# A change to a kernel

A Trainium2 kernel in raw Bass. Each change is traced through the code before it is run; then its result is given, and at the end why.

## The inputs

From the reference program:

~~~python
D_MODEL = 1024
BATCH = 1
SEQ = 256
DEPTH = 4
N_MIXERS = 3
HEAD_DIM = 64
N_HEADS = 12
MIX_WIDTH = N_HEADS * HEAD_DIM
N_MEM = 256
N_MEM_HEADS = 4
MEM_WIDTH = N_MEM_HEADS * HEAD_DIM
ROPE_DIM = HEAD_DIM // 4
ROPE_THETA = 500000.0
POS_OFFSET_RANGE = 8192
IDX_HEADS = 8
IDX_DIM = 64
TOPK_MAX = 256
QBLOCK_A = 64
DIL_PAIRS = ((128, 1), (512, 4), (2048, 16))
B_GROUP_HEADS = 4
B_V_DIM = MIX_WIDTH // B_GROUP_HEADS
MOBA_BLOCK = 256
MOBA_TOPK = 3
QBLOCK_C = 16
D_FF = -(-8 * D_MODEL // (3 * 256)) * 256
ALPHA = (2 * DEPTH) ** 0.25
BETA = (8 * DEPTH) ** -0.25
LN_EPS = 1e-5
WIDTH_A = 3 * MIX_WIDTH + IDX_HEADS * IDX_DIM + IDX_HEADS + IDX_DIM + MEM_WIDTH
WIDTH_BC = 3 * MIX_WIDTH + MEM_WIDTH
DEPTH_2 = 2
CHUNK = 64
D_MIX = D_MODEL
D_RET = D_MIX // 2
D_SB = D_MIX - D_RET
RET_HEADS = 4
RET_HEAD_DIM = D_RET // RET_HEADS
SB_HEADS = 8
SB_HEAD_DIM = D_SB // SB_HEADS
Q_BLOCK = 128
ROPE_BASE = 10000.0
EPS = 1e-6
ADA_SCALE = 0.2
D_IN = sum(SPLIT_SIZES)
def setup_inputs(seed=0):
    out = dict(first_inputs(seed))
    for name, value in second_inputs(seed + 1).items():
        if name != "x":
            out[name + "_2"] = value
    return out
def setup_inputs(seed=0):
    import zlib
    import numpy as np
    out = dict(_drawn_inputs(seed))
    spreads = {}
    factors = {'mem_ln_g': 8.0,
     'mem_ln_b': 8.0,
     'idx_kn_g': 8.0,
     'idx_kn_b': 8.0,
     'norm_g_2': 8.0,
     'b_ada_2': 3.584,
     'final_g_2': 2.796}
    for name, (base, spread) in spreads.items():
        noise = np.random.default_rng([zlib.crc32(name.encode()), seed]).standard_normal(out[name].shape)
        drawn = base * np.exp(spread * noise) if base else spread * noise
        out[name] = __import__('jax').numpy.asarray(drawn.astype(out[name].dtype))
    for name, factor in factors.items():
        out[name] = (out[name] * factor).astype(out[name].dtype)
    return out
~~~

## The kernel

This version passes the check below. Parts that the changes do not touch are left out, as marked.

~~~python
from collections import namedtuple
from contextlib import ExitStack
import numpy as np
import concourse.bass as bass
from concourse import mybir
F32 = mybir.dt.float32
F32R = mybir.dt.float32r
BF16 = mybir.dt.bfloat16
I32 = mybir.dt.int32
ALU = mybir.AluOpType
ACT = mybir.ActivationFunctionType
AX = mybir.AxisListType
P = 128
D = 1024
SEQ = 256
RB = SEQ // P
KC = D // P
KINDS = "ABCA"
LAST = len(KINDS) - 1
HD = 64
NH = 12
MIX = NH * HD
MEM_H = 4
MEMW = MEM_H * HD
IDX_H = 8
IDX_W = IDX_H * HD
# ... lines 27 to 29 left out
DIL = 3
DIL_H = 4
DIL_V = MIX // DIL_H
D_FF = 2816
FF_STEP = 256
FF_STEPS = D_FF // FF_STEP
# ... lines 36 to 39 left out
RET_H, RET_D = 4, 128
SB_H, SB_D = 8, 64
EPS_2 = 1e-6
ROPE_BASE = 10000.0
TW = 2048
BLK = 512
RAW = 3
# ... lines 47 to 53 stand in the diff
    def __init__(self, sem):
        self.sem, self.count, self.value = sem, 0, {}
    def hit(self, key=None, by=1):
        self.count += by
        if key is not None:
            self.value[key] = self.count
        return self.sem
    def at(self, key):
        return self.sem, self.value.get(key, -1)
    def now(self):
        return self.sem, self.count
class Ring:
    def __init__(self, sems, places):
        self.sems, self.places, self.uses = sems, places, 0
    def take(self):
        self.uses += 1
        return self.uses - 1
    def place(self, use):
        return self.places[use % len(self.places)]
    def sem(self, use):
        return self.sems[use % len(self.places)]
    def free(self, use):
        return self.sem(use), use // len(self.places)
    def out(self, use):
        return self.sem(use), use // len(self.places) + 1
# ... lines 79 to 81 left out
    def wait_ge(self, sem, value):
        assert value >= 0
        if self.seen.get(sem.num, 0) < value:
            self.e.wait_ge(sem, value)
            self.seen[sem.num] = value
# ... lines 87 to 93 left out
    def wait_ge(self, sem, value):
        pass
# ... lines 96 to 108 left out
class Plan:
    def __init__(self, gemm, wide, tr):
        self.gemms, self.wide, self.tr = gemm, wide, tr
        self.steps, self.tiles, self.ending = [], [], []
        self.owed, self.given_back, self.rounded, self.used, self.oldest = RING, 0, 0, {}, 0
        self.last, self.xt_uses, self.xt_last, self.before, self.gens = {}, {}, {}, {}, []
        self.blocks, self.ring_of, self.turns, self.units, self.unit_of = {}, {}, {}, {}, []
# ... lines 116 to 120 left out
    def add(self, what, job=None):
        self.steps.append((what, job))
# ... lines 123 to 126 left out
        for _ in range(self.rounded):
            self.add("low")
        self.rounded = 0
    def split(self):
        self.low()
        if self.owed:
            self.owed -= 1
            self.high()
        self.owed, self.given_back = self.owed + self.given_back, 0
    def tile(self, *what):
        self.tiles.append(Tile(*what))
        return len(self.tiles) - 1
    def xt(self, gen, rb, groups=(0, 1)):
        if gen not in self.gens and gen[0] != "mem":
# ... lines 141 to 146 left out
    def gemm(self, t, rb, half, gen, ring, use, kind="block", prompt=False, part=None):
        if part == 0:
            self.add("gemm", Gemm(t, rb, half, gen, ring, use, kind, part))
            return
        for r in range(RB) if kind in BOTH else (rb,):
            self.xt_last[gen, r] = t, rb
        self.last[t] = rb
        self.add("gemm", Gemm(t, rb, half, gen, ring, use, kind, part))
        self.used[t] = self.used.get(t, 0) + 1
        while self.used.get(self.oldest) == RB or self.oldest < t and self.tiles[self.oldest].name == "w_ada_2":
            back = self.tiles[self.oldest].name != "w_ada_2"
            self.given_back, self.owed = self.given_back + (back and not prompt), self.owed + (back and prompt)
            self.oldest += 1
    def step_background(self):
        if self.background and next(self.background[0], self) is self:
            self.background.pop(0)
    def beside(self, *generators):
        self.background[:] = [self.abreast(*self.background, *generators)]
# ... lines 165 to 167 left out
    def on(self):
        self.step_background()
        self.split()
# ... lines 171 to 174 left out
    def block(self, name, layer, cols, gen, then, what="half", late=None):
        uses = [self.gemms.take() for _ in range(RB)]
        for half in range(2):
# ... lines 178 to 189 left out
        uses = [self.gemms.take() for _ in range(2)]
        for half in range(2):
            t = self.tile(name, layer, cols, "half", 4 * half)
# ... lines 193 to 197 left out
    def group(self, blocks, gen, after, prompt=False, more=None):
        t = [[self.tile(name, layer, cols, what, 4 * half) for name, layer, cols, what, _ in blocks]
             for half in range(2)]
        t_more = self.tile(*more[:4], 0) if more else None
        uses_more = []
        for rb in range(RB):
# ... lines 204 to 218 left out
        for rb in range(RB):
# ... lines 220 to 222 left out
    def evacuate(self, where, silu=False, by=("act", "dve")):
        def then(rb, use, tile, ring="gemm"):
            self.blocks[where, rb] = use
            self.ring_of[where] = ring
            self.add("evac", Evac(where, rb, use, tile, silu, by[rb], ring))
        return then
    def turn(self, what, layer, rb, chunks, by):
        use = self.tr.take()
# ... lines 231 to 245 left out
        left = list(generators)
# ... lines 247 to 259 left out
    def memory_norm(self):
        for rb in range(RB):
            self.add("mem_stats", rb)
            self.add("gain", ("mem", rb))
            yield
            self.add("bias", ("mem", rb))
            yield
# ... lines 267 to 286 stand in the diff
                self.xt(("mem",), rb, (g,))
            self.on()
        return then
    def ada_tile(self):
        layer, c, half = self.ada_left.pop(0)
# ... lines 292 to 303 left out
        for rb in range(RB):
            self.add("ki_stats", (layer, rb))
        for rb in range(RB):
            self.add("rope", ("qi", layer, rb))
        yield
        for rb in range(RB):
            self.add("ki_norm", (layer, rb))
        yield
        for rb in range(RB):
            self.turn("qi", layer, rb, range(4), "act")
        yield
        for rb in range(RB):
            self.turn("ki", layer, rb, range(1), "act")
        yield
        for rb in range(RB):
# ... lines 319 to 328 left out
    def turn_heads(self, layer, what, rb, steps=1):
        self.add("rope", (what, layer, rb))
        for _ in range(steps):
# ... lines 332 to 335 left out
        for rb in range(RB):
# ... lines 337 to 340 left out
        pieces = nk // P * (1 if kind == "dil" else len(heads))
# ... lines 342 to 368 left out
        gen, out = ("ff", layer), ("ln2", layer)
# ... lines 370 to 373 left out
                self.add("gate", Ff(layer, step, rb, use, tile))
# ... lines 375 to 378 left out
        def down(step, t, rb, prompt=False, part=None):
# ... lines 380 to 410 left out
        for rb in range(RB):
# ... lines 412 to 453 left out
    def first_layer(self, layer):
        kind, gen, a, mix = KINDS[layer], ("in", layer), KINDS[:layer].count("A"), ("mix", layer)
        w_in = {"A": "w_in_a", "B": "w_in_b", "C": "w_in_c"}[kind]
        at = a if kind == "A" else 0
# ... lines 458 to 462 left out
        def proj(c):
            by = ("act", "act" if kind == "A" and c < 3 else "dve")
# ... lines 465 to 467 left out
        qi = (w_in, at, 3 * MIX, "half", self.evacuate(("qi", layer)))
        def queries(rb):
            def then():
# ... lines 471 to 486 stand in the diff
                uses_more.append(self.wide.take())
                for half in range(2):
                    self.gemm(halves[half], rb, half, gen, "gemm", use, prompt=True)
# ... lines 490 to 498 stand in the diff
                    self.beside(self.indexer_work(layer))
                self.on()
                self.gemm(t_more, rb, 0, gen, "wide", uses_more[rb], prompt=True)
                self.on()
            self.second_half(more, gen, uses_more)
        if layer == 0:
            self.block(w_in, at, 3 * MIX, gen, qi[-1])
            project(0)
            self.add("rope_tables")
            self.add("small")
# ... lines 509 to 515 stand in the diff
            first_columns(proj(0))
            project(1)
        else:
# ... lines 519 to 522 left out
        self.out_and_forward(layer)
    def attention(self, layer, gen, keys, values, tail):
        kind, mix = KINDS[layer], ("mix", layer)
# ... lines 526 to 532 stand in the diff
            self.beside(units)
            self.step_background()
        def keys_turned(rb):
            def then():
                self.beside(self.turn_heads(layer, "k", rb, 2 if kind == "A" and rb == 0 else 1))
                self.step_background() if late else self.on()
# ... lines 539 to 568 stand in the diff
        mix = ("mix", layer)
        key = ("ln1", layer)
        def sums(h):
            def then(rb, use, tile):
                job = Residual(key, rb, h, tile, "gemm", use, True)
# ... lines 574 to 644 left out
        units = [self.stick_breaking(layer, n) for n in range(SB_H // 2)]
# ... lines 646 to 649 left out
    def headed(self, units, steps):
        if steps:
            next(units[0])
            units[0] = self.begun(units[0])
        for _ in range(steps):
            yield
        yield from self.pipelined(units)
# ... lines 657 to 661 left out
        gen, mix = ("sin", layer), ("sout", layer)
# ... lines 663 to 687 left out
        first = [rotations(0), rows] if layer == 0 else [rows_rotations, self.on]
# ... lines 689 to 691 left out
        self.beside(self.pipelined([self.retention(layer, h) for h in range(RET_H)]))
        for c, what in ((4, "sq"), (5, "sk")):
# ... lines 694 to 717 left out
                late.append(Gated(layer, rb, h, tile, "gemm", use))
# ... lines 719 to 757 left out
        for layer in range(len(KINDS)):
            self.first_layer(layer)
        for layer in range(DEPTH_2):
# ... lines 761 to 765 left out
        self.place = {t: g for g, t in enumerate(self.places)}
        steps, highs, lows, done = [], iter(self.places), iter(self.places), 0
        for what, job in self.steps:
# ... lines 769 to 781 left out
def products(e, dst, a_hi, a_lo, b_hi, b_lo, first, last):
    e.matmul(dst, a_hi, b_hi, start=first, stop=False)
    e.matmul(dst, a_hi, b_lo, start=False, stop=False)
    return e.matmul(dst, a_lo, b_hi, start=False, stop=last)
# ... lines 786 to 794 left out
def accumulate(e, pieces, work, nk):
    banks = [pieces[n][0] for n, *_ in work]
    for i, (n, left, right, cols) in enumerate(work):
        dst = pieces[n][1] if cols is None else pieces[n][1][:, nk - cols:nk]
        m = e.matmul(dst, left, right, start=banks[i] not in banks[:i], stop=banks[i] not in banks[i + 1:])
    return m
def unit_keys(j):
# ... lines 802 to 811 stand in the diff
        if part in (6, 7):
            for use in plan.turns["rq" if part == 6 else "rk", layer]:
                engine.wait_ge(*K.turned.at(use))
        elif part == 3:
            engine.wait_ge(*K.turned.at(plan.rets[layer, RET_H - 1].out))
    if where == ("tail", 2):
        engine.wait_ge(*K.mods_stored[0].at(0))
    if where[0] == "sq" and where[1] == 0:
        engine.wait_ge(*K.multiplied.at((plan.down_tile[LAST, FF_STEPS - 1], 1)))
def tensor_program(pe, K):
    e, plan, psum = pe.e, K.plan, K.psum
    def xt(j):
        stage, rb, g = j.gen[0], j.rb, j.g
# ... lines 825 to 829 left out
        elif stage in ("in", "ff"):
# ... lines 831 to 850 left out
        for _ in range(count):
            e.matmul(psum[:, K.wide.place(0), :], K.zeros[:, 0:P], K.zeros[:, :], start=True, stop=True)
    def gemm(j):
        s, rb = plan.place[j.tile] % RING, j.rb
        hi, lo = K.w_hi[:, s, :], K.w_lo[:, s, :]
        pe.wait_ge(*K.halved(j.tile))
        if j.kind == "down":
            first, last = j.half == 0, j.half == FF_STEPS - 1
            if first:
                pe.wait_ge(*K.wide.free(j.use))
            pe.wait_ge(*K.tr.out(plan.ff_turn[j.gen[1], j.half]))
            parts = (0, 1) if j.part is None else (j.part,)
            for h, c in ((h, c) for h in range(2) for c in parts):
                left = [v[:, c, rb * P:rb * P + P] for v in (K.ht_hi[j.half % 4], K.ht_lo[j.half % 4])]
                w = c * D + h * BLK
                m = products(e, psum[:, K.wide.place(j.use) + h, :], left[0], left[1], hi[:, w:w + BLK],
# ... lines 867 to 899 stand in the diff
        rb, layer = j.rb, j.layer
        pe.wait_ge(*K.tr.free(j.use))
        if j.what in ("q", "k", "qi"):
# ... lines 903 to 911 left out
    def dots(j):
        nk = (j.rb + 1) * P
        for what in ("qi", "ki"):
# ... lines 915 to 921 left out
    def scores(j):
        rb, nk = j.rb, unit_keys(j)
        for use in plan.turns["q", j.layer] + plan.turns["k", j.layer]:
            pe.wait_ge(*K.tr.out(use))
        pe.wait_ge(*K.wide.free(j.wide))
        pe.wait_ge(*K.ld_masks.at(0))
# ... lines 928 to 936 stand in the diff
            h = j.heads[0]
            work = [(g, head_cols(K.qt, g * DIL_H + h, rb * P, P), head_cols(K.kt, g * DIL_H + h, 0, nk), None)
# ... lines 939 to 949 left out
    def turn_prob(j):
        nk, slot = unit_keys(j), j.prob % 2
        pieces = [(n, kb) for n in range(1 if j.kind == "dil" else len(j.heads)) for kb in range(nk // P)]
        for g, use in enumerate(j.turns):
# ... lines 954 to 962 left out
    def weigh(j):
        nk, slot, to = unit_keys(j), j.prob % 2, K.tr.place(j.out)
        pe.wait_ge(*K.tr.free(j.out))
        for use in j.turns:
            pe.wait_ge(*K.tr.out(use))
        for n, h in enumerate(j.heads):
            for kb in range(nk // P):
                if j.kind == "mem":
                    c0, w, rows = MEMW + h * HD, HD, K.kv
                else:
                    w, rows = DIL_V if j.kind == "dil" else HD, K.proj
                    c0 = 2 * MIX + h * w
# ... lines 975 to 983 stand in the diff
        layer, step = j
        use = plan.ff_turn[j]
        pe.wait_ge(*K.tr.free(use))
        for rb in range(RB):
            pe.wait_ge(*K.gemms.out(plan.up_use[layer, step, rb]))
# ... lines 989 to 1001 left out
        for use in plan.turns["rq", j.layer] + plan.turns["rk", j.layer]:
# ... lines 1003 to 1008 left out
        h, s, to = j.h, K.ret_s[j.h % 2], K.tr.place(j.out)
        pe.wait_ge(*K.tr.free(j.out))
        pe.wait_ge(*K.wide.out(j.wide))
        for kb in range(RB):
# ... lines 1013 to 1020 left out
        for what in ("sq", "sk"):
# ... lines 1022 to 1033 left out
        on = dict(start=False, skip_group_check=True)
# ... lines 1035 to 1043 left out
        to, weight = K.tr.place(j.out), K.sb_weight[j.pair % 2]
        pe.wait_ge(*K.tr.free(j.out))
        pe.wait_ge(*K.wide.out(j.wide))
        for kb in range(RB):
# ... lines 1048 to 1056 left out
    pieces = {"idle": idle, "xt": xt, "gemm": gemm, "turn": turn, "dots": dots, "scores": scores, "turn_prob": turn_prob,
              "weigh": weigh, "turn_h": turn_h, "ada": ada, "ret_scores": ret_scores,
              "ret_weigh": ret_weigh, "sb_scores": sb_scores, "sb_later": sb_later, "sb_weigh": sb_weigh}
    for what, job in plan.steps:
        if what in pieces:
            pieces[what](job)
def scalar_program(act, K):
    e, plan, psum = act.e, K.plan, K.psum
# ... lines 1065 to 1078 left out
        hi = K.mt_hi if j.gen[0] == "mem" else K.xt_hi
        before = plan.before.get(j.gen)
# ... lines 1081 to 1086 left out
    def rope_tables(_):
# ... lines 1088 to 1090 left out
    def constants(_):
        act.wait_ge(*K.ld_c.at(0))
        e.activation(K.col[:, :], K.col[:, :], ACT.Silu).then_inc(K.cond_silu.hit(0), 1)
    def evac(j):
        if j.by != "act":
# ... lines 1096 to 1103 stand in the diff
        act.wait_ge(*K.turned.at(j.use))
        v = psum[:, K.tr.place(j.use), 0:len(j.chunks) * P]
        if len(j.chunks) > 1:
            v = v.rearrange("p (c s) -> p c s", s=P)
        e.activation(K.turn_to(j), v, ACT.Copy, scale=K.turn_scale(j.what)).then_inc(K.tr.sem(j.use), 1)
# ... lines 1109 to 1125 left out
        nk, slot, joint = unit_keys(j), j.prob % 2, j.kind == "dil"
# ... lines 1127 to 1129 left out
        pieces = score_pieces(K, j.wide, DIL if joint else n_exp, nk, joint)
# ... lines 1131 to 1143 left out
        for g, use in enumerate(j.turns):
# ... lines 1145 to 1157 left out
        layer, step = j
        use = plan.ff_turn[j]
# ... lines 1160 to 1170 left out
        layer, rb = j
# ... lines 1172 to 1191 left out
        e.activation(buf, buf, ACT.Exp, scale=-1.0).then_inc(K.softened.hit(), 1)
        act.wait_ge(*K.softened.now())
        e.activation(buf, buf, ACT.Ln, bias=1.0).then_inc(K.softened.hit((j.layer, j.pair)), 1)
    def sb_halves(j):
        act.wait_ge(*K.kept.at((j.layer, j.pair)))
        if j.pair >= 2:
            act.wait_ge(*K.later_added.at((j.layer, j.pair - 2)))
        e.activation(K.keep_hi[j.pair % 2], K.sb_buf[j.pair % 2],
                     ACT.Copy).then_inc(K.keep_high.hit((j.layer, j.pair)), 1)
    def sb_later(j):
        z = psum[:, K.wide.place(j.wide):K.wide.place(j.wide) + 2, 0:384]
        act.wait_ge(*K.later_added.at((j.layer, j.pair)))
        if j.pair >= 2:
            act.wait_ge(*K.turned.at(plan.sticks[j.layer, j.pair - 2].out))
        e.activation(K.sb_weight[j.pair % 2], z, ACT.Exp).then_inc(K.wide.sem(j.wide), 1)
# ... lines 1207 to 1214 stand in the diff
        if what in pieces:
            pieces[what](job)
    act.wait_ge(*K.stored.now())
def vector_program(v, K):
    e, plan, psum = v.e, K.plan, K.psum
    halves = [slice(h * BLK, h * BLK + BLK) for h in range(2)]
    e.memset(K.zeros[:, :], 0.0).then_inc(K.zeroed.hit(0), 1)
# ... lines 1222 to 1252 left out
        hi, lo = (K.mt_hi, K.mt_lo) if j.gen[0] == "mem" else (K.xt_hi, K.xt_lo)
        at = (slice(None), slice(4 * j.g, 4 * j.g + 4), slice(j.rb * P, j.rb * P + P))
# ... lines 1255 to 1269 left out
        for rb in range(RB):
            e.tensor_scalar(K.ang[:, rb, :], K.inv[:, :], K.pos[:, rb:rb + 1], None,
                            ALU.mult).then_inc(K.stepped.hit(), 1)
        ang, turn, cos = K.ang[:, :, :], K.turns[:, :, :], K.rope_c[:, :, :]
# ... lines 1274 to 1277 left out
        for part in parts:
# ... lines 1279 to 1304 left out
        bank = source.place(j.use) + (j.h if j.key[0] == "ln2" else 0)
# ... lines 1306 to 1317 left out
        key, rb = j
        aggregate(rb, 2, 0, key)
    def gain(j):
        key, rb = j
        at = int(key == "mem")
        rows = K.mem_rows if key == "mem" else K.x
# ... lines 1324 to 1329 left out
    def bias(j):
        key, rb = j
        at = int(key == "mem")
        rows = K.mem_rows if key == "mem" else K.x
        v.wait_ge(*K.ld_bias.at(key))
        v.wait_ge(*K.inverse_root.at((key, rb)))
        for h in range(2):
            row = rows[:, rb, halves[h]]
            v.wait_ge(*K.gained.at((key, rb, h)))
            e.scalar_tensor_tensor(out=row, in0=row, scalar=K.rstd[:, rb, at:at + 1],
                                   in1=K.par[:, D + h * BLK:D + h * BLK + BLK],
                                   op0=ALU.mult, op1=ALU.add).then_inc(K.biased.hit((key, rb, h)), 1)
    def evac(j):
        if j.by != "dve":
# ... lines 1344 to 1351 stand in the diff
        x1, x2 = rows[:, :, 0:half], rows[:, :, half:2 * half]
        both = rows[:, :, 0:2 * half].rearrange("p h (n d) -> p h n d", d=half)
        v.wait_ge(*K.stepped.now())
        v.wait_ge(*K.roped.now())
        v.wait_ge(*K.rotated.now())
        e.tensor_tensor(t[0], both, c, ALU.mult).then_inc(K.stepped.hit(), 1)
        e.tensor_tensor(t[1], both, s, ALU.mult).then_inc(K.stepped.hit(), 1)
# ... lines 1359 to 1361 left out
    def rope(j):
        what, layer, rb = j
# ... lines 1364 to 1369 left out
        rows = K.turn_source(what, rb, layer)[:, 0:heads * HD].rearrange("p (h d) -> p h d", d=HD)
        rotary(rows, heads, ROPE_HALF, K.rope_c[:, rb, :], K.rope_s[:, rb, :],
               [K.rope_t[:, k, 0:2 * heads * ROPE_HALF] for k in range(2)], K.roped, j)
    def turn(j):
        if j.by != "dve":
            return
        dst, n = K.turn_to(j), len(j.chunks) * P
        v.wait_ge(*K.turned.at(j.use))
        e.tensor_scalar(dst, psum[:, K.tr.place(j.use), 0:n].rearrange("p (c s) -> p c s", s=P), K.turn_scale(j.what),
# ... lines 1379 to 1393 stand in the diff
        layer, rb = j
        a, at = KINDS[:layer].count("A"), IDX_W + IDX_H
        ki, ki2 = K.idx[:, rb, at:at + HD], K.idx[:, rb, at + HD:at + 2 * HD]
        v.wait_ge(*K.ld_kn[2 * a].at(0))
        v.wait_ge(*K.ld_kn[2 * a + 1].at(0))
        v.wait_ge(*K.variance.at((("ki", layer), rb)))
        e.scalar_tensor_tensor(out=ki, in0=ki, scalar=K.agg[:, rb, 0, 0:1], in1=K.kn_par[:, 2 * a, :],
                               op0=ALU.subtract, op1=ALU.mult).then_inc(K.stepped.hit(), 1)
# ... lines 1402 to 1410 left out
        rb, nk = j.rb, (j.rb + 1) * P
# ... lines 1412 to 1640 left out
def gpsimd_program(pool, K):
# ... lines 1642 to 1656 left out
    def load_norm(key):
# ... lines 1658 to 1662 left out
        e.dma_start(K.par[:, 0:D], rows(g)).then_inc(K.ld_gain.hit(key, 16), 16)
        e.dma_start(K.par[:, D:2 * D], rows(b)).then_inc(K.ld_bias.hit(key, 16), 16)
    def constants(_):
# ... lines 1666 to 1673 stand in the diff
        pool.wait_ge(*K.tr.out(plan.units[layer - 1, 1][-1].out))
        e.dma_start(K.kv[:, :, :], K.kv_outside[layer - 1]).then_inc(K.ld_kv.hit(layer, 16), 16)
    def power(key, rb, at, n):
# ... lines 1677 to 1753 left out
class Kernel:
    def __init__(self, nc, ctx, T, out):
# ... lines 1756 to 1760 left out
        def signal(name):
            s = Signal(semaphore(name))
            self.signals.append(s)
            return s
# ... lines 1765 to 1771 left out
        with ExitStack() as scope:
            scope.enter_context(nc.sbuf_tensor("below_memt", [P, 4096], F32))
            self.mt_hi = scope.enter_context(nc.sbuf_tensor("memt_high", [P, KC, SEQ], F32R))
            self.mt_lo = scope.enter_context(nc.sbuf_tensor("memt_low", [P, KC, SEQ], F32R))
        with ExitStack() as scope:
            scope.enter_context(nc.sbuf_tensor("below_ht", [P, 2048], F32))
            ht_hi = scope.enter_context(nc.sbuf_tensor("ht_high", [P, 4, 2, SEQ], F32R))
            ht_lo = scope.enter_context(nc.sbuf_tensor("ht_low", [P, 4, 2, SEQ], F32R))
        self.ht_hi, self.ht_lo = [[t[:, n, :, :] for n in range(4)] for t in (ht_hi, ht_lo)]
        with ExitStack() as scope:
            scope.enter_context(nc.sbuf_tensor("below_ada", [P, 12288], F32))
# ... lines 1783 to 1785 left out
        with ExitStack() as scope:
            scope.enter_context(nc.sbuf_tensor("below_keep_high", [P, 2048], F32))
            keep_hi = scope.enter_context(nc.sbuf_tensor("keep_high", [P, 2, 2, 384], F32R))
        with ExitStack() as scope:
            scope.enter_context(nc.sbuf_tensor("below_keep_low", [P, 8704], F32))
            keep_lo = scope.enter_context(nc.sbuf_tensor("keep_low", [P, 2, 2, 384], F32R))
        self.keep_hi, self.keep_lo = [[t[:, n, :, :] for n in range(2)] for t in (keep_hi, keep_lo)]
        arena = sb("arena", [P, 10240])
# ... lines 1794 to 1797 left out
        self.mixed = self.proj[:, :, 0:D]
        self.mem_rows = work[:, 0:2048].rearrange("p (r c) -> p r c", r=RB)
        kv_later = [arena[:, 1024:2048].rearrange("p (r c) -> p r c", r=RB),
# ... lines 1801 to 1807 stand in the diff
        self.kit = arena[:, 9728:9984]
        ff = [arena[:, BLK * n:BLK * n + BLK] for n in range(14)]
# ... lines 1810 to 1863 left out
        self.kv_outside, self.mods_outside = T["kv_outside"], T["mods_outside"]
        self.psum = ctx.enter_context(nc.psum_tensor("psum", [P, 8, BLK], F32))
        self.gemms = Ring([semaphore(f"product_{n}_out") for n in range(2)], (0, 1))
# ... lines 1867 to 1873 stand in the diff
        self.ld_x = [signal(f"ld_x{rb}") for rb in range(RB)]
        self.ld_mem = [signal(f"ld_mem{rb}") for rb in range(RB)]
# ... lines 1876 to 1899 left out
        self.ret_gated, self.sb_gated, self.gated = signal("ret_gated"), signal("sb_gated"), signal("gated")
        self.softened, self.kept, self.later_added = signal("softened"), signal("kept"), signal("later_added")
        self.keep_high, self.keep_low, self.tri_made = signal("keep_high"), signal("keep_low"), signal("tri_made")
# ... lines 1903 to 1932 stand in the diff
        w = TW // PIECES[t]
        return [slice(n * w, n * w + w) for n in range(PIECES[t])]
    def ring(self, name):
        return self.gemms if name == "gemm" else self.wide
    def made(self, where, n):
        return self.ring(self.plan.ring_of.get(where, "gemm")).out(self.plan.blocks[where, n])
    def turn_source(self, what, rb, layer):
        if what in ("qi", "ki"):
            return self.idx[:, rb, 0:IDX_W] if what == "qi" else self.idx[:, rb, IDX_W + IDX_H:IDX_W + IDX_H + 2 * HD]
        if what in ("q", "k"):
            c0 = MIX if what == "k" else 0
            return self.proj[:, rb, c0:c0 + MIX]
        return self.part2({"rq": 0, "rk": 1}[what])[:, rb, :]
    def turn_to(self, j):
        cols = slice(j.rb * P, j.rb * P + P)
# ... lines 1948 to 1955 left out
def stack_kernel(nc, T, out):
    with ExitStack() as ctx:
# ... lines 1958 to 1971 left out
        def _(e):
            scalar_program(Issue(e), K)
        @block.vector
        def _(e):
            vector_program(Issue(e), K)
        @block.gpsimd
        def _(e):
# ... lines 1979 to 1981 left out
def pack_weights(order, inputs):
    w = np.zeros((len(order), P, TW), np.float32)
    def chunks(a):
# ... lines 1985 to 1991 stand in the diff
            own = m[r, c0:min(c0 + BLK, 3 * MIX)]
            if c0 + BLK > 3 * MIX:
# ... lines 1994 to 2002 stand in the diff
        else:
            own = m[cols * FF_STEP:(cols + 1) * FF_STEP, :]
        own = chunks(own)
        w[n, :, 0:own.shape[1]] = own
    return w
def shape_constants():
# ... lines 2009 to 2011 left out
    pieces = [np.eye(P, dtype=np.float32), big(s >= q), big(s <= q)]
# ... lines 2013 to 2061 left out
~~~

## The check

Each version is built for the chip and then run in the instruction-level simulator with its race detector on. The run must end, and the outputs must be finite and agree with the reference within bounds. A version can fail by a data race, a semaphore race, a deadlock, NaN or inf, wrong values, a read of memory that it has not written, or a refusal by the build. The simulator fills memory that was never written with NaN and refuses most reads of bytes that still belong to an earlier tile.

## Change 1, to the kernel above

~~~diff
--- before.py
+++ after.py
@@ -47,7 +47,9 @@
 RING = 5
 PIECES = (4, 2)
 N_TILES = (3 * KINDS.count("A") + len(KINDS) * (2 * (5 + 1 + 2) + 3 * FF_STEPS) + DEPTH_2 * 2 * (6 + 8 + 2))
-BOTH = ("turned", "memory", "tail")
+BOTH = ("turned", "memory", "tail", "queries")
+BESIDE = MEMW + IDX_H + HD
+PAIRS = ((1, 2), (3, 0))
 BIG = -1.0e30
 TAKEN = -3.0e38
 class Signal:
@@ -267,20 +269,23 @@
         self.add("constants")
         self.load_norm(("ln1", 0))
     def memory(self):
-        for layer in (*range(1, len(KINDS)), 0):
-            uses = [self.gemms.take() for _ in range(2)]
-            for half in range(2):
-                t = self.tile("w_mem_kv", layer, 0, "half", 4 * half)
-                for n in range(2):
-                    self.gemm(t, n, half, ("mem",), "gemm", uses[n], "memory")
-                    if half:
-                        self.evacuate(("mem", layer))(n, uses[n], t)
-                    if layer == 1 and not half and not n:
-                        self.memory_rows(1)()
-                    else:
-                        self.on()
-            if layer:
-                self.add("park", layer)
+        self.first_memory_tile = len(self.tiles)
+        for pair in PAIRS:
+            for part, sort in (("keys", "memory"), ("values", "block")):
+                uses = [self.gemms.take() for _ in range(2)]
+                for half in range(2):
+                    t = self.tile("w_mem_kv", pair, part, "pair", 4 * half)
+                    for n in range(2):
+                        self.gemm(t, n, half, ("mem",), "gemm", uses[n], sort)
+                        if half:
+                            self.evacuate((part, pair))(n, uses[n], t)
+                        if t == self.first_memory_tile and not n:
+                            self.memory_rows(1)()
+                        else:
+                            self.on()
+            for layer in pair:
+                if layer:
+                    self.add("park", layer)
     def memory_rows(self, g):
         def then():
             for rb in range(RB):
@@ -471,16 +476,22 @@
                 self.beside(self.turn_heads(layer, "q", rb))
                 self.on()
             return then
-        def narrow(hooks):
-            t, uses = self.tile(w_in, at, None, "narrow", 0), [self.gemms.take() for _ in range(RB)]
-            for rb in range(RB):
-                self.gemm(t, rb, None, gen, "gemm", uses[rb], "narrow")
-                self.blocks[("ki", layer), rb] = uses[rb]
-                self.add("evac_ki", (layer, rb, uses[rb], t))
-                hooks[rb]()
+        def beside_out(rb, use, t):
+            self.blocks[("v", layer), rb] = use
+            self.add("evac_ki", (layer, rb, use, t))
+        def beside(hooks):
+            uses = [self.gemms.take() for _ in range(RB)]
+            for half in range(2):
+                t = self.tile(w_in, at, None, "beside", 4 * half)
+                for rb in range(RB):
+                    self.gemm(t, rb, half, gen, "gemm", uses[rb], "beside")
+                    if half:
+                        beside_out(rb, uses[rb], t)
+                    hooks[half][rb]()
         def first_columns(more):
             halves = [self.tile(w_in, at, 3 * MIX, "half", 4 * half) for half in range(2)]
-            t, t_more = self.tile(w_in, at, None, "narrow", 0), self.tile(*more[:4], 0)
+            t = [self.tile(w_in, at, None, "beside", 4 * half) for half in range(2)]
+            t_more = self.tile(*more[:4], 0)
             uses_more = []
             for rb in range(RB):
                 use, use_ki = self.gemms.take(), self.gemms.take()
@@ -490,9 +501,10 @@
                     if half:
                         qi[-1](rb, use, halves[half])
                     self.split()
-                self.gemm(t, rb, None, gen, "gemm", use_ki, "narrow", prompt=True)
-                self.blocks[("ki", layer), rb] = use_ki
-                self.add("evac_ki", (layer, rb, use_ki, t))
+                self.gemm(t[0], rb, 0, gen, "gemm", use_ki, "beside", prompt=True)
+                self.split()
+                self.gemm(t[1], rb, 1, gen, "gemm", use_ki, "beside", prompt=True)
+                beside_out(rb, use_ki, t[1])
                 if rb == 0:
                     late()
                 else:
@@ -509,7 +521,7 @@
             self.beside(self.memory_norm())
             project(1)
             self.drain()
-            narrow([self.memory_rows(0), self.on])
+            beside([[self.on, self.on], [self.memory_rows(0), self.on]])
             self.beside(self.indexer_work(layer))
             self.memory()
         elif kind == "A":
@@ -526,7 +538,7 @@
         own = [self.own_units(layer, rb) for rb in range(RB)]
         mem = [self.memory_unit(layer, rb) for rb in range(RB)]
         ahead = 1 if kind == "B" else 0
-        units = self.headed(own[0] + own[1][:ahead] + mem[:1] + own[1][ahead:] + mem[1:], 1 - ahead)
+        units = self.headed(own[0] + own[1][:ahead] + mem[:1] + own[1][ahead:] + mem[1:], 1 if kind == "C" else 0)
         def begin():
             self.on()
             self.drain()
@@ -539,30 +551,46 @@
             return then
         late = kind == "A" and layer
         self.group([keys], gen, [[self.on, keys_turned(0)], [self.step_background if late else self.on, keys_turned(1)]], True)
-        t_tail, t = [[self.tile(*what[:4], 4 * half) for half in range(2)] for what in (tail, values)]
+        if kind == "A":
+            t_tail = [self.tile(tail[0], tail[1], None, "queries", 0)] * 2
+        else:
+            t_tail = [self.tile(*tail[:4], 4 * half) for half in range(2)]
+        t = [self.tile(*values[:4], 4 * half) for half in range(2)]
         def some(n, tiles, where, sort, hooks):
             use = self.gemms.take()
             for half in range(2):
                 self.gemm(tiles[half], n, half, gen, "gemm", use, sort)
                 if half:
-                    self.evacuate(where)(n, use, tiles[half])
+                    self.evacuate(where, by=("act", "dve") if where[0] != "qm" else ("dve",) * 2)(n, use, tiles[half])
                 hooks[half]()
-        some(1, t_tail, ("tail", layer), "tail", [self.on, begin])
+            return use
+        if kind == "A":
+            some(0, t_tail, ("qm", layer), "queries", [self.on, begin])
+        else:
+            self.blocks[("qm", layer), 0] = some(1, t_tail, ("tail", layer), "tail", [self.on, begin])
         some(0, t, ("proj", layer, 3), "block", [self.on] * 2)
-        some(0, t_tail, ("tail", layer), "tail", [self.on] * 2)
+        if kind != "A":
+            use = some(0, t_tail, ("tail", layer), "tail", [self.on] * 2)
+            for rb in range(RB):
+                self.blocks[("v", layer), rb] = use
         def first_turned():
+            if kind == "A":
+                self.step_background()
             if kind != "B":
                 self.xt(mix, 0, (0,))
-            self.on()
+            self.split() if kind == "A" else self.on()
         def turned():
             if kind == "B":
                 self.step_background()
                 self.xt(mix, 0, (0,))
                 self.split()
+            if kind != "C":
                 self.step_background()
             assert len(self.units[layer, 0]) == len(own[0]) + 1
             self.xt(mix, 0, (1,))
-            if kind != "B":
+            if kind == "A":
+                self.split()
+            elif kind == "C":
                 self.on()
         some(1, t, ("proj", layer, 3), "block", [first_turned, turned])
     def out_and_forward(self, layer):
@@ -802,10 +830,10 @@
     return SEQ if j.kind == "mem" else (j.rb + 1) * P
 def place_left(engine, K, where):
     plan = K.plan
-    if where[:2] == ("proj", 0) and where[2] > 1 or where == ("tail", 0):
+    if where[:2] == ("proj", 0) and where[2] > 1:
         for layer in range(1, len(KINDS)):
             engine.wait_ge(*K.parked[layer].at(0))
-    if where == ("mem", 3):
+    if where[0] in ("keys", "values") and where[1] == PAIRS[1]:
         engine.wait_ge(*K.parked[1].at(0))
     if where[0] == "proj2":
         part, layer = where[2], where[1]
@@ -867,33 +895,31 @@
                              lo[:, w:w + BLK], first and c == 0, last and c == 1)
         else:
             ring = K.gemms if j.ring == "gemm" else K.wide
-            halves = (0, 1) if j.kind == "narrow" else (j.half,)
-            bank, w = ring.place(j.use), IDX_H + HD if j.kind == "narrow" else BLK
-            if 0 in halves:
+            bank, half = ring.place(j.use), j.half
+            w = {"beside": BESIDE, "queries": SEQ}.get(j.kind, BLK)
+            if half == 0:
                 pe.wait_ge(*ring.free(j.use))
             rows_hi, rows_lo = (K.mt_hi, K.mt_lo) if j.gen[0] == "mem" else (K.xt_hi, K.xt_lo)
-            turned = j.kind == "turned" or (j.kind, rb) in (("memory", 0), ("tail", 1))
-            for half in halves:
-                for r in range(RB) if j.kind in BOTH else (rb,):
-                    pe.wait_ge(*K.tr.out(plan.xt_uses[j.gen, r, half]))
-                for k in range(4) if j.part is None else range(2 * j.part, 2 * j.part + 2):
-                    if j.tile < len(PIECES):
-                        pe.wait_ge(*K.taken.at((j.tile, k * PIECES[j.tile] // 4)))
-                    kk = 4 * half + k
-                    at = (kk if j.kind == "narrow" else k) * w
-                    first, last = kk == 0, kk == KC - 1
-                    if j.kind in BOTH:
-                        for n in range(2):
-                            dst, c = psum[:, bank, n * SEQ:n * SEQ + SEQ], at + rb * SEQ
-                            cols = slice(c + n * P, c + n * P + P) if turned else slice(c, c + SEQ)
-                            rows = slice(None) if turned else slice(n * P, n * P + P)
-                            x_hi, x_lo, w_hi, w_lo = rows_hi[:, kk, rows], rows_lo[:, kk, rows], hi[:, cols], lo[:, cols]
-                            both = (w_hi, w_lo, x_hi, x_lo) if turned else (x_hi, x_lo, w_hi, w_lo)
-                            m = products(e, dst, *both, first and n == 0, last and n == 1)
-                    else:
-                        left = [v[:, kk, rb * P:rb * P + P] for v in (rows_hi, rows_lo)]
-                        m = products(e, psum[:, bank, 0:w], left[0], left[1], hi[:, at:at + w], lo[:, at:at + w],
-                                     first, last)
+            turned = j.kind in ("turned", "memory", "queries") or (j.kind, rb) == ("tail", 1)
+            for r in range(RB) if j.kind in BOTH else (rb,):
+                pe.wait_ge(*K.tr.out(plan.xt_uses[j.gen, r, half]))
+            for k in range(4) if j.part is None else range(2 * j.part, 2 * j.part + 2):
+                if j.tile < len(PIECES):
+                    pe.wait_ge(*K.taken.at((j.tile, k * PIECES[j.tile] // 4)))
+                kk = 4 * half + k
+                at = (kk if j.kind == "queries" else k) * w
+                first, last = kk == 0, kk == KC - 1
+                if j.kind in BOTH:
+                    for n in range(2):
+                        dst, c = psum[:, bank, n * SEQ:n * SEQ + SEQ], at + rb * SEQ
+                        cols = slice(c + n * P, c + n * P + P) if turned else slice(c, c + SEQ)
+                        rows = slice(None) if turned else slice(n * P, n * P + P)
+                        x_hi, x_lo, w_hi, w_lo = rows_hi[:, kk, rows], rows_lo[:, kk, rows], hi[:, cols], lo[:, cols]
+                        both = (w_hi, w_lo, x_hi, x_lo) if turned else (x_hi, x_lo, w_hi, w_lo)
+                        m = products(e, dst, *both, first and n == 0, last and n == 1)
+                else:
+                    left = [v[:, kk, rb * P:rb * P + P] for v in (rows_hi, rows_lo)]
+                    m = products(e, psum[:, bank, 0:w], left[0], left[1], hi[:, at:at + w], lo[:, at:at + w], first, last)
         if j.part != 0:
             m.then_inc(K.multiplied.hit((j.tile, rb)), 1)
     def turn(j):
@@ -928,9 +954,9 @@
         if j.kind == "mem":
             if j.layer:
                 pe.wait_ge(*K.ld_kv.at(j.layer))
-            for n in range(2):
-                pe.wait_ge(*K.made(("mem", 0), n))
-            pe.wait_ge(*K.made(("tail", j.layer), 1))
+            for made in K.kv_ready(0):
+                pe.wait_ge(*made)
+            pe.wait_ge(*K.made(("qm", j.layer), 0))
             work = [(n, head_cols(K.qmt, h, rb * P, P), head_cols(K.mkt, h, 0, SEQ), None) for n, h in enumerate(j.heads)]
             bias = []
         elif j.kind == "dil":
@@ -975,9 +1001,13 @@
                     if c0 < 4 * BLK:
                         pe.wait_ge(*K.made(("proj", j.layer, 3), kb))
                     if c0 + w > 4 * BLK:
-                        pe.wait_ge(*K.made(("tail", j.layer), 0))
+                        pe.wait_ge(*K.made(("v", j.layer), kb))
                 c = n * (nk // P) + kb
-                m = e.matmul(psum[:, to, n * w:n * w + w], K.probt[slot][:, c * P:c * P + P], rows[:, kb, c0:c0 + w],
+                if j.kind == "own" and c0 >= 4 * BLK:
+                    right = K.last_values(j.layer, kb)[:, c0 - 4 * BLK:c0 - 4 * BLK + w]
+                else:
+                    right = rows[:, kb, c0:c0 + w]
+                m = e.matmul(psum[:, to, n * w:n * w + w], K.probt[slot][:, c * P:c * P + P], right,
                              start=kb == 0, stop=kb == nk // P - 1)
         m.then_inc(K.turned.hit(j.out), 1)
     def turn_h(j):
@@ -1096,8 +1126,14 @@
             return
         act.wait_ge(*K.multiplied.at((j.tile, j.rb)))
         place_left(act, K, j.where)
-        e.activation(K.evac_to(j.where, j.rb), K.evac_from(j), ACT.Silu if j.silu else ACT.Copy,
-                     scale=K.evac_scale(j.where, j.rb)).then_inc(K.ring(j.ring).sem(j.use), 1)
+        for to, out in zip(K.evac_to(j.where, j.rb), K.evac_from(j)):
+            m = e.activation(to, out, ACT.Silu if j.silu else ACT.Copy, scale=K.evac_scale(j.where, j.rb))
+        m.then_inc(K.ring(j.ring).sem(j.use), 1)
+    def evac_ki(j):
+        layer, rb, use, tile = j
+        act.wait_ge(*K.keys_out.at((layer, rb)))
+        e.activation(K.last_values(layer, rb), psum[:, K.gemms.place(use), 0:MEMW],
+                     ACT.Copy).then_inc(K.gemms.sem(use), 1)
     def turn(j):
         if j.by != "act":
             return
@@ -1207,8 +1243,8 @@
     def final(rb):
         act.wait_ge(*K.finished.at(rb))
         e.dma_start(K.out[rb * P:rb * P + P, :], K.x[:, rb, :]).then_inc(K.stored.hit(rb, 16), 16)
-    pieces = {"high": high, "xt": xt, "rope_tables": rope_tables, "constants": constants, "evac": evac, "turn": turn,
-              "dots": dots, "scores": scores, "turn_prob": turn_prob, "gate": gate, "turn_h": turn_h,
+    pieces = {"high": high, "xt": xt, "rope_tables": rope_tables, "constants": constants, "evac": evac, "evac_ki": evac_ki,
+              "turn": turn, "dots": dots, "scores": scores, "turn_prob": turn_prob, "gate": gate, "turn_h": turn_h,
               "ada_halves": ada_halves, "rms": rms, "ret_weigh": ret_weigh, "sb_scores": sb_scores,
               "sb_halves": sb_halves, "sb_later": sb_later, "final": final}
     for what, job in plan.steps:
@@ -1344,8 +1380,9 @@
             return
         v.wait_ge(*K.multiplied.at((j.tile, j.rb)))
         place_left(v, K, j.where)
-        e.tensor_scalar(K.evac_to(j.where, j.rb), K.evac_from(j), K.evac_scale(j.where, j.rb), None,
-                        ALU.mult).then_inc(K.ring(j.ring).sem(j.use), 1)
+        for to, out in zip(K.evac_to(j.where, j.rb), K.evac_from(j)):
+            m = e.tensor_scalar(to, out, K.evac_scale(j.where, j.rb), None, ALU.mult)
+        m.then_inc(K.ring(j.ring).sem(j.use), 1)
     def rotary(rows, heads, half, cos, sin, tmp, done, key):
         t = [w.rearrange("p (h n d) -> p h n d", n=2, d=half) for w in tmp]
         c, s = (w.unsqueeze(1).unsqueeze(1).broadcast_to([P, heads, 2, half]) for w in (cos, sin))
@@ -1379,15 +1416,15 @@
                         None, ALU.mult).then_inc(K.tr.sem(j.use), 1)
     def evac_ki(j):
         layer, rb, use, tile = j
-        bank, rows = psum[:, K.gemms.place(use), :], K.idx[:, rb, :]
+        bank, rows = psum[:, K.gemms.place(use), MEMW:BESIDE], K.idx[:, rb, :]
         v.wait_ge(*K.multiplied.at((tile, rb)))
         e.tensor_scalar(rows[:, IDX_W:IDX_W + IDX_H], bank[:, 0:IDX_H], float((IDX_H * HD) ** -0.5), None,
                         ALU.mult).then_inc(K.stepped.hit(), 1)
         e.tensor_copy(rows[:, IDX_W + IDX_H:IDX_W + IDX_H + HD],
-                      bank[:, IDX_H:IDX_H + HD]).then_inc(K.gemms.sem(use), 1)
+                      bank[:, IDX_H:IDX_H + HD]).then_inc(K.keys_out.hit((layer, rb)), 1)
     def ki_stats(j):
         layer, rb = j
-        v.wait_ge(*K.made(("ki", layer), rb))
+        v.wait_ge(*K.keys_out.at((layer, rb)))
         e.bn_stats(K.stats[:, rb, 0, :], K.idx[:, rb, IDX_W + IDX_H:IDX_W + IDX_H + HD]).then_inc(K.stepped.hit(), 1)
         aggregate(rb, 1, 0, ("ki", layer))
     def ki_norm(j):
@@ -1666,8 +1703,8 @@
         e.dma_start(K.causal[:, :], T["causal"]).then_inc(K.ld_causal.hit(0, 16), 16)
         e.dma_start(K.masks[:, :], T["masks"]).then_inc(K.ld_masks.hit(0, 16), 16)
     def park(layer):
-        for n in range(2):
-            pool.wait_ge(*K.made(("mem", layer), n))
+        for made in K.kv_ready(layer):
+            pool.wait_ge(*made)
         e.dma_start(K.kv_outside[layer - 1], K.kv_made(layer)).then_inc(K.parked[layer].hit(0, 16), 16)
     def load_kv(layer):
         pool.wait_ge(*K.parked[layer].at(0))
@@ -1801,7 +1838,8 @@
                     arena[:, 2048:5120].rearrange("p (r c) -> p r c", r=RB)[:, :, 0:BLK]]
         self.kv_later = [kv_later[0], kv_later[1], kv_later[0]]
         self.qt = arena[:, 5120:6656].rearrange("p (c s) -> p c s", s=SEQ)
-        self.zeros = arena[:, 9984:10240].bitcast(BF16)
+        self.zeros32 = arena[:, 9984:10240]
+        self.zeros = self.zeros32.bitcast(BF16)
         self.kt = arena[:, 6656:8192].rearrange("p (c s) -> p c s", s=SEQ)
         self.qmt = arena[:, 8192:8704].rearrange("p (c s) -> p c s", s=SEQ)
         self.qit = arena[:, 8704:9728].rearrange("p (c s) -> p c s", s=SEQ)
@@ -1867,7 +1905,7 @@
         self.wide = Ring([semaphore(f"wide_{n}_out") for n in range(2)], (2, 4))
         self.tr = Ring([semaphore(f"turn_{n}_out") for n in range(2)], (6, 7))
         self.first_raw = [signal(f"first_raw_{n}") for n in range(4)]
-        self.zeroed = signal("zeroed")
+        self.zeroed, self.keys_out = signal("zeroed"), signal("keys_out")
         self.raw = [signal(f"w_raw_{n}") for n in range(RAW)]
         self.high, self.taken, self.multiplied = signal("w_high"), signal("w_taken"), signal("multiplied")
         self.turned, self.xt_high, self.scored = signal("turned"), signal("xt_high"), signal("scored")
@@ -1903,30 +1941,45 @@
         self.finished = signal("finished")
         self.plan = Plan(self.gemms, self.wide, self.tr)
     def width(self, t):
-        return KC * (IDX_H + HD) if self.plan.tiles[t].what == "narrow" else TW
+        return KC // 2 * BESIDE if self.plan.tiles[t].what == "beside" else TW
     def part2(self, c):
         return self.parts[c]
     def kv_made(self, layer):
         return self.kv_later[layer - 1] if layer else self.kv
+    def kv_ready(self, layer):
+        pair = next(pair for pair in PAIRS if layer in pair)
+        return [self.made(("keys", pair), pair.index(layer))] + [self.made(("values", pair), rb) for rb in range(RB)]
+    def last_values(self, layer, rb):
+        if layer == 0:
+            return (self.zeros32, self.ret_s[1][:, 0:MEMW])[rb]
+        return self.proj[:, rb, 4 * BLK:3 * MIX]
     def shift_row(self, layer):
         return self.shift_rows[layer]
     def evac_to(self, where, rb):
         if where[0] == "qi":
-            return self.idx[:, rb, 0:IDX_W]
-        if where[0] == "mem":
-            return self.kv_made(where[1])[:, :, MEMW * rb:MEMW * rb + MEMW]
+            return [self.idx[:, rb, 0:IDX_W]]
+        if where[0] == "keys":
+            return [self.kv_made(where[1][rb])[:, :, 0:MEMW]]
+        if where[0] == "values":
+            return [self.kv_made(layer)[:, rb, MEMW:2 * MEMW] for layer in where[1]]
+        if where[0] == "qm":
+            return [self.qmt]
         if where[0] == "tail":
-            return self.qmt if rb else self.proj[:, :, 4 * BLK:3 * MIX]
+            return [self.qmt if rb else self.proj[:, :, 4 * BLK:3 * MIX]]
         if where[0] in ("sq", "sk"):
-            return (self.sqt if where[0] == "sq" else self.skt)[:, 2 * rb:2 * rb + 2, :]
+            return [(self.sqt if where[0] == "sq" else self.skt)[:, 2 * rb:2 * rb + 2, :]]
         if where[0] == "proj2":
-            return self.part2(where[2])[:, rb, :]
-        return self.proj[:, rb, where[2] * BLK:where[2] * BLK + BLK]
+            return [self.part2(where[2])[:, rb, :]]
+        return [self.proj[:, rb, where[2] * BLK:where[2] * BLK + BLK]]
     def evac_from(self, j):
         bank = self.psum[:, self.ring(j.ring).place(j.use), :]
-        return bank.rearrange("p (n c) -> p n c", n=2) if j.where[0] in ("mem", "tail", "sq", "sk") else bank
+        if j.where[0] == "values":
+            return [bank[:, n * MEMW:n * MEMW + MEMW] for n in range(2)]
+        return [bank.rearrange("p (n c) -> p n c", n=2) if j.where[0] in ("keys", "qm", "tail", "sq", "sk") else bank]
     def evac_scale(self, where, rb):
-        return SB_D ** -0.5 if where[0] == "sq" else HD ** -0.5 if where[0] == "tail" and rb else 1.0
+        if where[0] == "sq":
+            return SB_D ** -0.5
+        return HD ** -0.5 if where[0] == "qm" or where[0] == "tail" and rb else 1.0
     def halved(self, t, whole=False):
         return self.taken.at(t if t >= len(PIECES) else (t, PIECES[t] - 1 if whole else 0))
     def piece_cols(self, t):
@@ -1985,7 +2038,7 @@
         k, n = a.shape
         return a.reshape(k // P, P, n).transpose(1, 0, 2).reshape(P, -1)
     for n, (name, layer, cols, what, k0) in enumerate(order):
-        m = inputs[name][layer]
+        m = inputs[name][layer[0] if what == "pair" else layer]
         r = slice(k0 * P, k0 * P + 4 * P)
         if what == "half" and isinstance(cols, tuple):
             c0 = cols[1] * BLK
@@ -1994,9 +2047,14 @@
                 own = np.concatenate([own, m[r, m.shape[1] - MEMW:]], axis=1)
         elif what == "half":
             own = m[r, cols:cols + BLK]
-        elif what == "narrow":
+        elif what == "pair":
+            c0 = MEMW if cols == "values" else 0
+            own = np.concatenate([inputs[name][n][r, c0:c0 + MEMW] for n in layer], axis=1)
+        elif what == "beside":
             c0 = 3 * MIX + IDX_W
-            own = m[:, c0:c0 + IDX_H + HD]
+            own = np.concatenate([m[r, 4 * BLK:3 * MIX], m[r, c0:c0 + IDX_H + HD]], axis=1)
+        elif what == "queries":
+            own = m[:, m.shape[1] - MEMW:]
         elif what == "up":
             c0 = cols * FF_STEP
             own = np.concatenate([m[r, c0:c0 + FF_STEP], m[r, D_FF + c0:D_FF + c0 + FF_STEP]], axis=1)
~~~

### Trace

**Step 1. The hunks in order.**
- Constants: `BOTH` gains "queries"; `BESIDE` = 256+8+64 = 328; `PAIRS`.
- `memory`: key tiles and value tiles per pair of layers; `park` after each pair.
- `narrow` becomes `beside`: two half tiles, one gemms bank per row block. `first_columns` likewise, with an added `split`.
- `attention`: head steps, a "queries" tile for kind A, "qm" and "v" block names, changed background steps.
- `place_left`: the ("tail", 0) wait goes; "keys"/"values" of the second pair wait for `parked[1]`.
- PE `gemm`, `scores`, `weigh`: widths, waits, right operand from `last_values`.
- ACT and DVE `evac` loop over lists; ACT gains `evac_ki`; DVE `evac_ki` signals `keys_out`.
- `park` waits on `kv_ready`; `zeros32`, `width`, `evac_to`, `evac_from`, `evac_scale` and packing follow.

**Step 2. Tile count and widths.** Does `N_TILES` still hold? Memory before: 4 layers × 2 = 8. Now: 2 pairs × 2 parts × 2 halves = 8. Kind A gains one beside tile (2 against 1) and loses one tail tile (1 against 2), so the total is unchanged. Beside packs 4 chunks × 328 = 1312, and `width` gives 8//2·328 = 1312. Queries packs 8 × 256 = 2048 = TW, and the gemm reads `at = kk * 256`, up to 7·256+256 = 2048. The "pair" tile joins 256+256 = 512 columns per chunk, 2048 in all. Sizes agree.

**Step 3. Memory layout.** Keys use kind "memory", turned for both n. For rb=0, `c = k*512 + 0`, the features of pair[0]; for rb=1, `+256`, pair[1]. The result in PSUM is [P, 2, 256], evacuated to `kv_made(where[1][rb])[:, :, 0:MEMW]`, the layout that `mkt` reads. Values use "block": rows rb·128, 512 columns, split to `kv_made(layer)[:, rb, MEMW:2*MEMW]` for the two layers in pair order, which `kv[:, kb, MEMW + h*HD...]` reads. `kv_ready(0)` gives ("keys",(3,0)) index 1 and both value blocks. That matches.

**Step 4. Reuse of `kv_later[0]`.** Layers 1 and 3 share arena 1024:2048. Can keys of layer 3 overwrite layer 1 before it is stored? The evacuation calls `place_left`, which waits `K.parked[1]`. The park DMA waits for keys index 0 and both values of pair (1,2), all earlier in the plan; it is issued before the second pair's steps. No cycle, and the DMA's full 16 is required, which is what the Trainium skill's DMA page asks for.

**Step 5. Two instructions, one increment.** `for to, out in zip(...)` puts `then_inc` only on the last. Does the increment cover the first? The Trainium skill's PSUM page calls the ScalarE and VectorE queues strict FIFO. The old `evac_ki` also read a bank with `tensor_scalar` and released it only by the later `tensor_copy`'s `gemms.sem`, so the check accepted that a later increment covers an earlier read. For the first write the same in-order completion is needed; it fits, though no printed line proves the write case.

**Step 6. PSUM sharing in `evac_ki`.** DVE reads columns 256:328 of the bank, then ACT reads 0:256 of the same bank. A collision on the bank would be an error. ACT first does `wait_ge(*K.keys_out.at((layer, rb)))`, hit by DVE's second and last read. `gemms.sem(use)` now comes once, from ACT. Bank release therefore follows both engines. `ki_stats` waits on `keys_out`, and the index weights' write precedes it in the queue.

**Step 7. `zeros32` as value storage.** In layer 0, rb 0 goes to arena 9984:10240, the bytes of `K.zeros`. Does an idle matmul read them later? The printed idle loop writes `K.wide.place(0)`; no wait on `wide.free` shows next to it, which suits only warm-up before wide is used. The gemm of the beside tile follows such idles on PE, and ACT's write follows that gemm through `multiplied` and `keys_out`. The memset is earlier on DVE. Where "idle" is placed, and whether `sb_later` uses `K.zeros`, is left out.

**Step 8. `ret_s[1]`.** Row block 1 of layer 0 goes to `ret_s[1][:, 0:MEMW]`. Its dtype, size and aliases are left out. The printed retention use is in the second stack, long after. Reads in `weigh`: heads 8 to 11 give c0 = 2048..2240, so `c0 - 4*BLK` = 0..192 plus 64 fits 256, guarded by `made(("v", layer), kb)`. Layer B's head at 1920..2112 straddles, but "dil" keeps `rows`. Other layers get the same proj bytes as before. The kind name "own" for layer 0 is set in left-out lines.

**Step 9. The removed tail wait.** Formerly tail 0 wrote proj columns 2048:2304, in the way of the unparked copies. Layer 0 now writes no such columns: `last_values` diverts them and "qm" goes to `qmt`. In layer 3 the proj columns are written after the input projection, whose input depends on the preceding feed-forward; the last down product needs `turn_h` for both row blocks. The removed wait is not missed.

**Step 10. The queries tile used twice.** `t_tail = [tile]*2` makes `used` 2 = RB after the second gemm, not earlier. `multiplied.hit((tile, 0))` is taken twice; the key keeps the later count, so evacuation and reload wait for the second half. `last[t]` is 0, consistent with that key. The start flag is at kk=0, n=0, the stop at kk=7, n=1: one group per bank.

**Step 11. Plan order in attention, kind A.** Could `weigh` be queued on PE before its values' gemm? Pipelined steps now: 1 at `begin`, 2 after values half 0, 3 after half 1 and its evacuation, 4 in `first_turned`, 5 in `turned`. Before, one of six went to the head, leaving five before the assertion on `units`: the same five. `xt(mix, 0, (0,))` again follows four. Step 2 now precedes half 1 of the values, which is new for A; kind B had exactly this timeline with zero head steps. The A unit's own stages are left out, yet pipelining is shared. Kinds B and C come out unchanged.

**Step 12. Weight ring in `first_columns`.** Row block 0 needs halves (2), beside (2) and `t_more` (1): five live tiles, and RING is 5. Nothing more is needed until row block 1 releases the first. A `split` stands after each half and one was added between the beside gemms, so each tile has its issue point, provided earlier credits came back, which the left-out steps decide.

**Step 13. Weighing.** No printed line leads to a fault; shapes, counts and waits agree. The riskiest new access is ACT's write of `last_values(0, rb)` over `zeros32` and `ret_s[1]`, closed on the writing side by `act.wait_ge(*K.keys_out.at((layer, rb)))` and on the reading side by `K.made(("v", j.layer), kb)`. Remaining risk is a left-out alias or a plan-order deadlock in kind A. The forecast is a pass.

Verdict before the run: it passes the check (chance of passing: 77 in 100).

### Result

The version passed the check. It also gave the right result on a Trainium2 chip.

## Why change 1 passed

A near version failed with a data race:

~~~text
PsumBankConflict: PSUM bank conflict (core 0): Activation READ(psum) and the earlier DVE READ(psum) both use PSUM bank 0, partitions 0-31, and nothing orders them: the earlier instruction is DVE instruction #53 and engine Activation is only synchronized with DVE instructions through #33.
[cut]
~~~

From that version to this one:

~~~diff
--- before.py
+++ after.py
@@ -478,5 +478,5 @@
             return then
         def beside_out(rb, use, t):
-            self.blocks[("ki", layer), rb] = self.blocks[("v", layer), rb] = use
+            self.blocks[("v", layer), rb] = use
             self.add("evac_ki", (layer, rb, use, t))
         def beside(hooks):
@@ -1132,7 +1132,7 @@
     def evac_ki(j):
         layer, rb, use, tile = j
-        act.wait_ge(*K.multiplied.at((tile, rb)))
+        act.wait_ge(*K.keys_out.at((layer, rb)))
         e.activation(K.last_values(layer, rb), psum[:, K.gemms.place(use), 0:MEMW],
-                     ACT.Copy).then_inc(K.values_out.hit((layer, rb)), 1)
+                     ACT.Copy).then_inc(K.gemms.sem(use), 1)
     def turn(j):
         if j.by != "act":
@@ -1421,10 +1421,9 @@
         e.tensor_scalar(rows[:, IDX_W:IDX_W + IDX_H], bank[:, 0:IDX_H], float((IDX_H * HD) ** -0.5), None,
                         ALU.mult).then_inc(K.stepped.hit(), 1)
-        v.wait_ge(*K.values_out.at((layer, rb)))
         e.tensor_copy(rows[:, IDX_W + IDX_H:IDX_W + IDX_H + HD],
-                      bank[:, IDX_H:IDX_H + HD]).then_inc(K.gemms.sem(use), 1)
+                      bank[:, IDX_H:IDX_H + HD]).then_inc(K.keys_out.hit((layer, rb)), 1)
     def ki_stats(j):
         layer, rb = j
-        v.wait_ge(*K.made(("ki", layer), rb))
+        v.wait_ge(*K.keys_out.at((layer, rb)))
         e.bn_stats(K.stats[:, rb, 0, :], K.idx[:, rb, IDX_W + IDX_H:IDX_W + IDX_H + HD]).then_inc(K.stepped.hit(), 1)
         aggregate(rb, 1, 0, ("ki", layer))
@@ -1907,5 +1906,5 @@
         self.tr = Ring([semaphore(f"turn_{n}_out") for n in range(2)], (6, 7))
         self.first_raw = [signal(f"first_raw_{n}") for n in range(4)]
-        self.zeroed, self.values_out = signal("zeroed"), signal("values_out")
+        self.zeroed, self.keys_out = signal("zeroed"), signal("keys_out")
         self.raw = [signal(f"w_raw_{n}") for n in range(RAW)]
         self.high, self.taken, self.multiplied = signal("w_high"), signal("w_taken"), signal("multiplied")
~~~

The riskiest place is the gemms bank that two engines now evacuate. DVE reads columns 256 to 327 (`MEMW:BESIDE`) and ACT reads 0 to 255 (`0:MEMW`). Disjoint columns do not help: the PSUM skill page says two engines on one bank and quadrant collide, reads against reads included.

ACT's `act.wait_ge(*K.keys_out.at((layer, rb)))` keeps it right. That signal comes from DVE's `tensor_copy`, its second and last read of the bank. ACT then raises `K.gemms.sem(use)`, so the bank is freed after both engines.

In the near version ACT waited only for `multiplied`, as DVE's `tensor_scalar` does. DVE's `v.wait_ge(*K.values_out.at((layer, rb)))` stood between its two reads, so it ordered only the `tensor_copy` against ACT. The message reports an Activation read against the earlier DVE read #53 on bank 0, with ACT synchronized with DVE only through #33. #53 is likely that `tensor_scalar`; the message does not name the operation. Hunk 2 moves ACT behind `keys_out`, and hunk 3 removes the wait in the middle and raises `keys_out` at the end. The rule comes from the message and the skill page, which agree.

The trace in hindsight. The forecast was right. Step 6 decided it: it names the collision of two reads in one bank and closes it with `keys_out`.

Step 11 is false where it says "kind B had exactly this timeline". Kind A takes five background steps before the assertion. Kind B takes eight: one in `begin`, two after values, two after tail, one in `first_turned`, two in `turned`. The five for A, before and now, recount correctly.

Steps 7, 8, 9, 11 and 12 rested partly on left-out lines: idle placement, the `ret_s` layout, the proj alias, the unit stages and earlier ring credits. The pass settles these for this build, as it does step 5's doubt about one increment covering two writes; it proves no general rule.

To carry over. When the evacuation of one PSUM bank and quadrant is split between ScalarE and VectorE, check that one engine waits for the other's last access to that bank and quadrant, even if both only read disjoint columns. A wait placed between one engine's two reads leaves the first unordered.
